# A change to a kernel

A Trainium2 kernel in raw Bass. Each change is traced through the code before it is run; then its result is given, and at the end why.

## The inputs

From the reference program:

~~~python
D_MODEL = 1024
BATCH = 1
SEQ = 2048
DEPTH = 1
HEAD_DIM = 64
N_HEADS_A = 8
N_HEADS_B = 8
WIDTH_A = N_HEADS_A * HEAD_DIM
WIDTH_B = N_HEADS_B * HEAD_DIM
MIX_WIDTH = WIDTH_A + WIDTH_B
IN_SIZES = (WIDTH_A, WIDTH_A, WIDTH_A, WIDTH_B, WIDTH_B, WIDTH_B, MIX_WIDTH)
IN_COLS = sum(IN_SIZES)
DILATED_CONFIGS = ((128, 1), (512, 4), (2048, 16))
BLK = 128
N_BUCKETS = 32
MAX_DISTANCE = 2048
LN_EPS = 1e-5
DEEPNORM_ALPHA = (2.0 * DEPTH) ** 0.25
DEEPNORM_BETA = (8.0 * DEPTH) ** -0.25
kernel_name = "hybrid_dilated_stickbreaking_deepnorm"
_drawn_inputs = setup_inputs
def setup_inputs(seed: int = 0) -> dict:
    key = jax.random.key(seed)
    ks = jax.random.split(key, 10)
    x = jax.random.normal(ks[0], (BATCH, SEQ, D_MODEL), jnp.float32)
    ln0_g = 1.0 + 0.02 * jax.random.normal(ks[1], (D_MODEL,), jnp.float32)
    ln0_b = 0.02 * jax.random.normal(ks[2], (D_MODEL,), jnp.float32)
    col_scale = np.ones((IN_COLS,), np.float32)
    offs = np.concatenate([[0], np.cumsum(IN_SIZES)])
    col_scale[offs[2]:offs[3]] = DEEPNORM_BETA
    col_scale[offs[5]:offs[6]] = DEEPNORM_BETA
    w_in = (jax.random.normal(ks[3], (DEPTH, D_MODEL, IN_COLS), jnp.float32)
            * (D_MODEL ** -0.5) * jnp.asarray(col_scale))
    w_out = (jax.random.normal(ks[4], (DEPTH, MIX_WIDTH, D_MODEL), jnp.float32)
             * (MIX_WIDTH ** -0.5) * DEEPNORM_BETA)
    b_out = 0.02 * jax.random.normal(ks[5], (DEPTH, D_MODEL), jnp.float32)
    ln_g = 1.0 + 0.02 * jax.random.normal(ks[6], (DEPTH, D_MODEL), jnp.float32)
    ln_b = 0.02 * jax.random.normal(ks[7], (DEPTH, D_MODEL), jnp.float32)
    rel_bias = 0.5 * jax.random.normal(ks[8], (N_BUCKETS, N_HEADS_A), jnp.float32)
    return {"x": x, "ln0_g": ln0_g, "ln0_b": ln0_b, "w_in": w_in, "w_out": w_out,
            "b_out": b_out, "ln_g": ln_g, "ln_b": ln_b, "rel_bias": rel_bias}
def setup_inputs(seed=0):
    import zlib
    import numpy as np
    out = dict(_drawn_inputs(seed))
    spreads = {}
    factors = {'ln0_b': 2.73, 'b_out': 3.228, 'ln_g': 2.74, 'ln_b': 2.868, 'rel_bias': 8.0}
    for name, (base, spread) in spreads.items():
        noise = np.random.default_rng([zlib.crc32(name.encode()), seed]).standard_normal(out[name].shape)
        drawn = base * np.exp(spread * noise) if base else spread * noise
        out[name] = __import__('jax').numpy.asarray(drawn.astype(out[name].dtype))
    for name, factor in factors.items():
        out[name] = (out[name] * factor).astype(out[name].dtype)
    return out
~~~

## The kernel

This version passes the check below. Parts that the changes do not touch are left out, as marked.

~~~python
from contextlib import ExitStack
import numpy as np
import concourse.bass as bass
from concourse import mybir
F32 = mybir.dt.float32
F32R = mybir.dt.float32r
ALU = mybir.AluOpType
ACT = mybir.ActivationFunctionType
T = 2048
D = 1024
DH = 64
HEADS = 8
WIDTH = HEADS * DH
# ... lines 14 to 17 left out
TB = T // P
CH = 512
NCH = T // CH
# ... lines 21 to 25 left out
TOE = 3 * P
# ... lines 27 to 67 left out
class Memory:
    def __init__(self, nc, stack):
        self.nc, self.stack = nc, stack
        self.semaphores = []
    def sb(self, name, shape, dtype=F32):
        return self.stack.enter_context(self.nc.sbuf_tensor(name, shape, dtype))
    def ps(self, name, shape=(P, CH)):
        return self.stack.enter_context(self.nc.psum_tensor(name, list(shape), F32))
    def ring(self, name, n, shape, dtype=F32):
        return [self.sb(f"{name}{i}", shape, dtype) for i in range(n)]
    def banks(self, name, n):
# ... lines 79 to 81 left out
    def sem(self, name):
        self.semaphores.append(self.stack.enter_context(self.nc.semaphore(name)))
# ... lines 84 to 89 left out
def front_phase(nc, block, x, w_tiles, ln_g, ln_b, rel_bias, onehot, toe_d, qk_hi_d, qk_lo_d, gate_d, va_d, dv_d,
                vend_d, wa_d, h_d, toe_moves, ident, mv, rstd, h_hi, h_lo):
    toe_sent, toe_spread, toe_stored = toe_moves
    LEAD = 3
    STEPS = NCH * KD
# ... lines 95 to 115 left out
    with ExitStack() as stack:
        m = Memory(nc, stack)
# ... lines 118 to 131 left out
        tp = m.banks("ln_tp", T_SLOTS)
        acc = m.banks("proj", ACC_SLOTS)
        vtp = m.banks("vtp", V_SLOTS)
# ... lines 135 to 142 left out
        full_done, hi_done, lo_done = m.sem("h_full_done"), m.sem("h_hi_done"), m.sem("h_lo_done")
# ... lines 144 to 172 left out
        def store(sp, n):
# ... lines 174 to 179 left out
            if kind == "qk":
                sp.dma_start(qk_hi_d[row:row + P, cols], hi).then_inc(done, 16)
                sp.dma_start(qk_lo_d[row:row + P, cols], lo).then_inc(done, 16)
            elif kind == "gate":
                sp.dma_start(gate_d[row:row + P, cols], lo).then_inc(done, 16)
# ... lines 185 to 187 left out
            else:
                src = st[n % ST_SLOTS][:].rearrange("p (b h x) -> p b h x", b=QB, h=2)
                for hh in range(2):
                    for dst in (va_d[0][2 * j + hh, :, ch * QB:(ch + 1) * QB, :],
                                va_d[1][2 * j + hh, :, ch, :].rearrange("(b p) x -> p b x", p=P),
                                va_d[2][2 * j + hh, cols, :].rearrange("(b p) x -> p b x", p=P)):
# ... lines 194 to 204 left out
        @block.sync
        def _(sp):
# ... lines 207 to 226 left out
            def store_h(i):
                sp.wait_ge(lo_done, STEPS)
# ... lines 229 to 275 left out
        @block.gpsimd
        def _(pool):
# ... lines 278 to 280 left out
            pool.memset(ident[:], 0.0).then_inc(ident_step, 1)
            pool.wait_ge(ident_step, 1)
            pool.affine_select(out=ident[:], in_=ident[:], compare_op=ALU.not_equal, fill=1.0,
                               base=0, pattern=[[-1, P]], channel_multiplier=1) \
                .then_inc(ident_step, 1)
            for n in range(TB):
                pool.wait_ge(mv_done, n + 1)
                pool.tensor_scalar(rstd[:, n:n + 1], mv[:, n, 1:2], EPS, None, ALU.add) \
                    .then_inc(var_done, 1)
                pool.wait_ge(var_done, n + 1)
                pool.tensor_tensor(rstd[:, n:n + 1], rstd[:, n:n + 1], neg_half[:], ALU.pow) \
# ... lines 292 to 297 left out
            for first_of in range(0, len(PAIRED), X_SLOTS):
# ... lines 299 to 303 left out
                for i, (c, h) in enumerate(some):
                    pool.dma_start(toe_d[c, h:h + 2, :, :].rearrange("h p u -> p h u"),
                                   x_sb[i][:, 0:2 * TOE].rearrange("p (h u) -> p h u", h=2)).then_inc(toe_stored, 16)
                pool.wait_ge(toe_stored, 16 * (first_of + len(some)))
        @block.tensor
        def _(pe):
            def transposes(s):
# ... lines 311 to 313 left out
                if s >= T_SLOTS:
                    pe.wait_ge(lo_done, s - T_SLOTS + 1)
                for j in range(QB):
                    last = pe.transpose(tp[s % T_SLOTS][:, j * P:(j + 1) * P],
                                        x_sb[(QB * g + j) % X_SLOTS][:, k * P:(k + 1) * P], ident[:])
# ... lines 319 to 333 left out
            def transpose_values(n):
# ... lines 335 to 340 left out
                for b in range(QB):
                    last = pe.transpose(vtp[v % V_SLOTS][:, b * P:(b + 1) * P],
                                        tin[v % 2][:, b * P:(b + 1) * P], ident[:])
# ... lines 344 to 347 left out
            for s in range(STEPS):
                g, k = divmod(s, KD)
                pe.wait_ge(lo_done, s + 1)
# ... lines 351 to 360 left out
            for n in range(MAIN, len(GROUPS)):
# ... lines 362 to 375 left out
                if n == VB_LAST + 2:
                    pe.wait_ge(vend_done, 4 * NCH)
                    for j in range(4):
                        last = pe.transpose(tp[0][0:2 * TB, j * P:(j + 1) * P],
                                            vend[:, j, :, :].rearrange("p a b -> p (a b)"), ident[:])
                    last.then_inc(vend_tp, 1)
        @block.scalar
        def _(act):
            with nc.allow_non_contiguous_dma("two short vectors"):
                act.dma_start(g_col[:], ln_g.rearrange("(k p) -> p k", p=P)).then_inc(col_loaded, 16)
                act.dma_start(b_col[:], ln_b.rearrange("(k p) -> p k", p=P)).then_inc(col_loaded, 16)
# ... lines 387 to 461 left out
        @block.vector
        def _(dve):
            def moments(n):
# ... lines 465 to 470 left out
                dve.bn_aggr(mv[:, n, :], stats[n % 2][:]).then_inc(mv_done, 1)
            def normalise(n):
                dve.wait_ge(rstd_done, n + 1)
                dve.tensor_scalar(x_sb[n % X_SLOTS][:], x_sb[n % X_SLOTS][:], mv[:, n, 0:1],
                                  rstd[:, n:n + 1], ALU.subtract, ALU.mult).then_inc(xh_done, 1)
# ... lines 476 to 479 left out
            def low_h(s):
                g, k = divmod(s, KD)
                dve.wait_ge(hi_done, s + 1)
                dve.tensor_tensor(h_lo[g][:, k, :], tp[s % T_SLOTS][:], h_hi[g][:, k, :].bitcast(F32),
                                  ALU.subtract).then_inc(lo_done, 1)
# ... lines 485 to 572 left out
class StickEnd:
    def __init__(self, close, stored, banks, results, values):
        self.close, self.stored = close, stored
        self.banks, self.results = banks, results
        self.values = values
class HeadTiles:
    QK_LOADS = 5
    FIRST_LOADS = 2 * QK_LOADS
    def __init__(self, nc, stack, h_hi, h_lo):
        m = Memory(nc, stack)
# ... lines 583 to 588 left out
    def add_odd(self, nc, stack):
        m = Memory(nc, stack)
        for tiles, name in ((self.k_both, "k_both"), (self.q_hi2, "q_hi2"), (self.q_lo0, "q_lo0")):
            tiles.append(m.sb(name, [P, T], F32R)[:])
    def add_ordered(self, nc, stack, tail):
        m = Memory(nc, stack)
        self.k_res = {1: m.sb("k_res4", [P, T], F32R)}
        self.q_hi_res = {1: m.sb("q_hi_res4", [P, T], F32R), 2: tail.q_hi_res16}
        self.q_lo_res = {1: m.sb("q_lo_res4", [P, T], F32R), 2: tail.q_lo_res16}
# ... lines 598 to 607 left out
    def load_qk(self, sp, qk_hi_d, qk_lo_d, head, par, loaded, cols=slice(0, T)):
        q, k = head * DH, head * DH + WIDTH
        for tile, half, src, row in ((self.k_both, 0, qk_hi_d, k), (self.k_both, DH, qk_lo_d, k),
                                     (self.q_hi2, 0, qk_hi_d, q), (self.q_hi2, DH, qk_hi_d, q),
                                     (self.q_lo0, 0, qk_lo_d, q)):
            sp.dma_start(tile[par][half:half + DH, cols].bitcast(F32), src[bass.ds(row, DH), cols]) \
                .then_inc(loaded, 16)
    def load_bias(self, sp, toe_d, head, par):
        for c in range(3):
            flat = toe_d[c, bass.ds(head, 1), :, :].rearrange("o a b -> o (a b)")
            band = flat[:, P - 1:P - 1 + P * (TOE - 1)].rearrange("o (i u) -> (o i) u", u=TOE - 1)
            sp.dma_start(self.bias[par][:, c, :], band[:, 0:2 * P]).then_inc(self.bias_loaded[par], 16)
def stick_phase(nc, block, front, heads, a_stored, y_stored, h_hi, h_lo, wa_d, h_d, qk_hi_d, qk_lo_d, gate_d, dv_d, vend_d,
                toe_d, selector, mask, ident, y_d):
    QB_STEPS = NCH * (NCH + 1) // 2 * QB
    UNITS = [(h, g, c) for h in range(HEADS) for g in range(NCH) for c in range(g, -1, -1)]
    STEPS = len(UNITS) * QB
# ... lines 625 to 664 left out
    with ExitStack() as stack:
        m = Memory(nc, stack)
# ... lines 667 to 690 left out
        z_ps, t_ps, o_ps = m.banks("z_ps", Z_SLOTS), m.banks("wt_ps", T_SLOTS), m.banks("o_ps", 2)
        acc = m.banks("proj_a", 2)
# ... lines 693 to 701 left out
        t_done, hi_done, lo_done = m.sem("wt_done"), m.sem("wt_hi_done"), m.sem("wt_lo_done")
        av_done, low_copied, sum_done, y_done = (m.sem("b_av_done"), m.sem("o_low_copied"),
                                                 m.sem("y_sum_done"), m.sem("b_y_done"))
        def store_y(sp, n):
            h, g = divmod(n, NCH)
            sp.wait_ge(y_done, n + 1)
            sp.dma_start(y_d[WIDTH + h * DH:WIDTH + (h + 1) * DH, g * CH:(g + 1) * CH], y_sum[n % 2][:]) \
                .then_inc(y_stored[n % 2], 16)
        def store_a(sp, a):
# ... lines 711 to 714 left out
            if kind == "qk":
                sp.dma_start(qk_hi_d[row:row + P, cols], hi).then_inc(a_stored[a % 2], 16)
                sp.dma_start(qk_lo_d[row:row + P, cols], lo).then_inc(a_stored[a % 2], 16)
            else:
                sp.dma_start(gate_d[row:row + P, cols], lo).then_inc(a_stored[a % 2], 16)
# ... lines 720 to 722 left out
        @block.sync
        def _(sp):
            def load_k(h, c):
# ... lines 726 to 729 left out
                sp.dma_start(k_both[h % 2][0:DH, cols].bitcast(F32), qk_hi_d[row:row + DH, cols]) \
                    .then_inc(k_loaded[h % 2][c], 16)
                sp.dma_start(k_both[h % 2][DH:P, cols].bitcast(F32), qk_lo_d[row:row + DH, cols]) \
                    .then_inc(k_loaded[h % 2][c], 16)
            def load_q(n):
# ... lines 735 to 738 left out
                for dst, src in ((q_hi2[n % Q_SLOTS][0:DH, :], qk_hi_d), (q_hi2[n % Q_SLOTS][DH:P, :], qk_hi_d),
                                 (q_lo0[n % Q_SLOTS][0:DH, :], qk_lo_d)):
# ... lines 741 to 753 left out
            def load_gate(n):
# ... lines 755 to 757 left out
                sp.dma_start(gate[n % 2][:], gate_d[WIDTH + h * DH:WIDTH + (h + 1) * DH, g * CH:(g + 1) * CH]) \
# ... lines 759 to 770 left out
            def load_first(upto):
# ... lines 772 to 775 left out
                heads.load_qk(sp, qk_hi_d, qk_lo_d, 0, 0, heads.first_loaded, cols)
            def load_first_bias():
                heads.load_bias(sp, toe_d, 0, 0)
# ... lines 779 to 835 left out
        @block.gpsimd
        def _(pool):
# ... lines 838 to 841 left out
            for n in range(GROUPS):
                if n == FIRST_FREE:
                    pool.wait_ge(a_done, A_TILES * (NCH - 1))
                    heads.set_zeros(pool, heads.q_lo0[0])
# ... lines 846 to 851 left out
        @block.tensor
        def _(pe):
# ... lines 854 to 867 left out
            def transpose_block(n):
# ... lines 869 to 871 left out
                if n >= T_SLOTS:
                    pe.wait_ge(lo_done, n - T_SLOTS + 1)
                for i in range(first_block(n), QB):
                    last = pe.transpose(t_ps[n % T_SLOTS][:, i * P:(i + 1) * P],
                                        W[(QB * u + i) % W_SLOTS][:, j * P:(j + 1) * P], ident[:])
                last.then_inc(t_done, 1)
            def values(n):
# ... lines 879 to 891 left out
                pe.wait_ge(lo_done, n + 1)
# ... lines 893 to 925 left out
        @block.scalar
# ... lines 927 to 966 left out
        @block.vector
        def _(dve):
# ... lines 969 to 983 left out
            def low_part(n):
# ... lines 985 to 988 left out
                dve.tensor_tensor(WT_lo[n % PART_SLOTS][:, cols], t_ps[n % T_SLOTS][:, cols],
                                  WT_hi[n % PART_SLOTS][:, cols].bitcast(F32), ALU.subtract).then_inc(lo_done, 1)
# ... lines 991 to 1020 left out
    return StickEnd(close, stored, [(w_done, STEPS), (lo_done, STEPS), (a_second, A_GROUPS)], (sum_done, GROUPS),
                    (av_done, QB_STEPS * (HEADS - 1)))
def dilated_phase(nc, block, stick, heads, tail, w_out, qk_hi_d, qk_lo_d, gate_d, va_d, toe_d, ident, y_d):
    TURN_HEADS = 2
    PAIRS = HEADS // TURN_HEADS
    NTILE = TB
# ... lines 1027 to 1044 left out
    STEPS = TURN_HEADS * NB
    OBANKS = 3 * NTILE // 4
# ... lines 1047 to 1052 left out
    BANKS_AFTER = [[bank for bank in range(OBANKS)
                    if bank in [bank_of(t[0], t[1]) for t in bunch if t[1] % 4 == 3]] for bunch, _ in BUNCHES]
    with ExitStack() as stack:
        m = Memory(nc, stack)
# ... lines 1057 to 1059 left out
        heads.add_odd(nc, stack)
        k_both, q_hi2, q_lo0, bias = heads.k_both, heads.q_hi2, heads.q_lo0, heads.bias
# ... lines 1062 to 1064 left out
        heads.add_ordered(nc, stack, tail)
        v = [m.sb("va0", [P, TB, 2 * DH], F32R), m.sb("va1", [P, TB, 2 * DH], F32R), va2]
        rows, moved, gate, y_pos, term = tail.rows, tail.moved, tail.gate, tail.y_pos, tail.term
        neg_m, diff, weight, den, factor = tail.neg_m, tail.diff, tail.weight, tail.den, tail.factor
        s_ps, t_ps = m.banks("s_ps", 2), m.banks("pt_ps", 2)
        o_ps, y_ps = m.banks("oa_ps", 2), m.banks("y_ps", 2)
        move_d = [nc.dram_tensor(f"move{i}_d", [T, ROW], F32) for i in range(2)]
        qk_loaded, bias_loaded = heads.qk_loaded, heads.bias_loaded
        v_loaded = m.sems("va_loaded", 3)
        ordered, pool_passed = m.sem("a_ordered"), m.sem("a_pool_passed")
        gate_loaded, rows_back = tail.gate_loaded, tail.rows_back
        s_done, min_done, exp_done = m.sem("s_done"), m.sem("min_done"), m.sem("exp_done")
        pt_done, hi_done, lo_done = m.sem("pt_done"), m.sem("pt_hi_done"), m.sem("pt_lo_done")
        pv_done, low_copied, rows_done = m.sem("pv_done"), m.sem("oa_low_copied"), m.sem("rows_done")
# ... lines 1079 to 1081 left out
        small, diff_done, weigh_done = m.sem("small_step"), m.sem("diff_done"), m.sem("weigh_done")
# ... lines 1083 to 1089 left out
        tail.all_rows_back, tail.all_gates_loaded = MOVES * HEADS, 16 * PAIRS
        def run_turns(eng, one_step):
            for s in range(STEPS):
                one_step(0, None, s)
            with eng.Fori(1, PAIRS) as it:
                for s in range(STEPS):
                    one_step(it, it - 1, s)
            for s in range(STEPS, STEPS + LAG_O):
                one_step(PAIRS - 1, None, s)
        @block.sync
        def _(sp):
            def load_values(head, c):
                src = va_d[c][bass.ds(head, 1), :, :, :] if c < 2 else va_d[c][bass.ds(head, 1), :, :]
# ... lines 1103 to 1105 left out
            def finish(pair):
                for ch in range(NCH):
                    sp.wait_ge(gated, 2 + at(pair, NCH, ch + 1))
                    sp.dma_start(y_d[bass.ds(pair * P, P), ch * CH:(ch + 1) * CH],
                                 gate[:, ch * CH:(ch + 1) * CH]).then_inc(y_stored, 16)
                sp.wait_ge(y_stored, at(pair, 16 * NCH, 16 * NCH))
            def load_gate(pair):
                sp.dma_start(gate[:], gate_d[bass.ds(pair * P, P), :]).then_inc(gate_loaded, 16)
            def load_head(it, par):
                if par == 1:
                    if not (isinstance(it, int) and it == 0):
                        sp.wait_ge(min_done, 2 + at(it, STEPS, 0))
                else:
                    sp.wait_ge(min_done, 2 + at(it, STEPS, -NB))
                heads.load_qk(sp, qk_hi_d, qk_lo_d, at(it, 2, par), par, qk_loaded[par])
                heads.load_bias(sp, toe_d, at(it, 2, par), par)
            def rows_of(it, par, c):
                sp.wait_ge(rows_done, 2 + at(it, 2 * OBANKS, par * OBANKS + bank_of(c, NTILE - 1) + 1))
# ... lines 1124 to 1137 left out
            def head(it, par, last=False):
# ... lines 1139 to 1150 left out
                if last:
                    tail.load_ahead(sp, w_out, y_d)
# ... lines 1153 to 1170 left out
            with sp.Fori(1, PAIRS - 1) as it:
                head(it, 0)
                head(it, 1)
            head(PAIRS - 1, 0)
            head(PAIRS - 1, 1, last=True)
        @block.tensor
        def _(pe):
# ... lines 1178 to 1180 left out
            for semaphore, count in stick.banks:
                pe.wait_ge(semaphore, count)
            pe.sem_inc(min_done, 2)
            pe.sem_inc(lo_done, 2)
            pe.sem_inc(rows_done, 2)
            def scores(it, b):
                par, bunch = b // NB, BUNCHES[b % NB][0]
                if b % NB == 0:
                    first = isinstance(it, int) and it == 0
                    if first:
                        pe.wait_ge(heads.zeros_set, par + 1)
                    if first and par == 0:
                        pe.wait_ge(heads.first_loaded, 16 * HeadTiles.FIRST_LOADS)
# ... lines 1194 to 1198 left out
                pe.wait_ge(min_done, at(it, STEPS, b + 1))
                for c, idx, r, n, nk, col in bunch:
# ... lines 1201 to 1206 left out
                    if c > 0 and not in_place:
                        q_hi, q_lo, q = heads.q_hi_res[c], heads.q_lo_res[c], slice(idx * P, (idx + 1) * P)
                    if c == 1 and not in_place:
                        keys, k = heads.k_res[c], slice((idx - nk + 1) * P, (idx + 1) * P)
# ... lines 1211 to 1214 left out
            def transpose_weights(it, b):
                width = BUNCHES[b % NB][1]
                pe.wait_ge(exp_done, NEG_SLOTS + at(it, STEPS, b + 1))
                pe.wait_ge(lo_done, at(it, STEPS, b + 1))
                for col in range(0, width, P):
                    last = pe.transpose(t_ps[b % 2][:, col:col + P], prob[b % SCORE_SLOTS][:, col:col + P], ident[:])
                last.then_inc(pt_done, 1)
            def values(it, b):
# ... lines 1223 to 1225 left out
                pe.wait_ge(lo_done, 2 + at(it, STEPS, b + 1))
                for c, idx, r, n, nk, col in bunch:
                    bank = par * OBANKS + bank_of(c, idx)
                    if idx == 0:
                        pe.wait_ge(v_loaded[c], at(it, 32 * V_LOADS[c], 16 * V_LOADS[c] * (par + 1)))
                    if idx % 4 == 0:
                        pe.wait_ge(rows_done, at(it, 2 * OBANKS, bank + 1))
# ... lines 1233 to 1239 left out
            def transpose_pair(pair):
                pe.wait_ge(merged, 1 + at(pair, 2, 2))
                for ch in range(NCH):
                    pe.wait_ge(gated, at(pair, NCH, ch + 1))
                    for j in range(4):
                        last = pe.transpose(y_ps[ch % 2][:, j * P:(j + 1) * P],
                                            y_pos[:, ch * 4 + j, :], ident[:])
# ... lines 1247 to 1257 left out
        @block.scalar
        def _(act):
            act.sem_inc(exp_done, NEG_SLOTS)
            act.sem_inc(low_copied, 2)
            def weights(it, b):
                par, bunch = b // NB, BUNCHES[b % NB][0]
                act.wait_ge(min_done, 2 + at(it, STEPS, b + 1))
# ... lines 1265 to 1275 left out
            def copy_low(it, par, bank, b):
                n = par * OBANKS + bank
                act.wait_ge(pv_done, PART_SLOTS + at(it, STEPS, b + 1))
                act.wait_ge(rows_done, at(it, 2 * OBANKS, n + 1))
# ... lines 1280 to 1298 left out
        @block.vector
        def _(dve):
            dve.sem_inc(gated, 2)
            def minima(it, b):
# ... lines 1303 to 1315 left out
                last.then_inc(min_done, 1)
            def low_part(it, b):
# ... lines 1318 to 1320 left out
                dve.tensor_tensor(PT_lo[b % PART_SLOTS][:, 0:width], t_ps[b % 2][:, 0:width],
                                  PT_hi[b % PART_SLOTS][:, 0:width].bitcast(F32), ALU.subtract).then_inc(lo_done, 1)
            def add_halves(it, par, bank, b):
                n = par * OBANKS + bank
                dve.wait_ge(low_copied, 2 + at(it, 2 * OBANKS, n + 1))
                src = o_ps[n % 2][:].rearrange("p (i a d) -> p i a d", i=4, a=2)
                c, quad = ORDER[bank // 4], bank % 4
                dve.tensor_tensor(rows[par][:, c, 4 * quad:4 * quad + 4, 0:DH], src[:, :, 0, :],
                                  o_low[n % 2][:], ALU.add).then_inc(rows_done, 1)
# ... lines 1330 to 1342 left out
            def weigh_sums(it, par):
# ... lines 1344 to 1351 left out
                dve.tensor_tensor(factor[:], weight[:], den[:, 0, :].unsqueeze(1).broadcast_to([P, 3, NTILE]),
                                  ALU.mult).then_inc(weigh_done, 1)
# ... lines 1354 to 1377 left out
        @block.gpsimd
        def _(pool):
            def merge(it, par):
                h = at(it, 2, par)
                pool.wait_ge(weigh_done, h + 1)
# ... lines 1383 to 1389 left out
                        pool.tensor_tensor(out, src, share, ALU.mult).then_inc(pool_step, 1)
                    else:
                        pool.tensor_tensor(term[:], src, share, ALU.mult).then_inc(pool_step, 1)
                        pool.wait_ge(pool_step, h * 4 + 2 * c)
                        last = pool.tensor_tensor(out, out, term[:], ALU.add)
                        if c == 1:
                            last.then_inc(pool_step, 1)
                            pool.wait_ge(pool_step, h * 4 + 3)
                        else:
                            last.then_inc(merged, 1)
            def order(it, par):
                turn, other = (it, 0) if par == 1 else (at(it, 1, -1), 1)
                pool.wait_ge(qk_loaded[par], at(it, 16 * HeadTiles.QK_LOADS, 16 * HeadTiles.QK_LOADS * par))
                for c in ORDER[:2]:
                    through = max(n for n in range(NB) if BUNCHES[n][0][0][0] == c) + 1
                    pool.wait_ge(s_done, at(turn, STEPS, other * NB + through))
                    pool.sem_inc(pool_passed, 1)
                    heads.order(pool, c, par, ordered)
            pool.sem_inc(merged, 1)
            for semaphore, count in stick.stored:
                pool.wait_ge(semaphore, count)
            heads.set_zeros(pool, heads.q_lo0[1])
            pool.wait_ge(heads.zeros_set, 2)
            order(0, 1)
            merge(0, 0)
            order(1, 0)
            with pool.Fori(1, PAIRS - 1) as it:
                merge(it - 1, 1)
                order(it, 1)
                merge(it, 0)
                order(at(it, 1, 1), 0)
            merge(PAIRS - 2, 1)
            order(PAIRS - 1, 1)
# ... lines 1423 to 1428 stand in the diff
    K_AHEAD = 4
    def __init__(self, nc, stack, h_hi, h_lo):
        m = Memory(nc, stack)
        self.rows = m.ring("rows", 2, [P, 3, TB, ROW])
        self.moved = m.sb("moved", [P, 2, TB, ROW])
        self.y_pos = m.sb("y_pos", [P, TB, P])
        self.term = m.sb("term", [P, TB, DH])
        self.gate = m.sb("gate_a", [P, T])
        self.neg_m = m.sb("neg_m", [P, TB])
        self.diff, self.weight, self.den, self.factor = (m.sb(name, [P, 3, TB])
                                                         for name in ("diff", "weight", "den", "factor"))
        self.q_hi_res16, self.q_lo_res16 = m.sb("q_hi_res16", [P, T], F32R), m.sb("q_lo_res16", [P, T], F32R)
        hi, lo = h_hi[:].rearrange("p k c -> p (k c)"), h_lo[:].rearrange("p k c -> p (k c)")
        self.wo_hi = [hi[:, i * D:(i + 1) * D] for i in range(self.AHEAD)]
        self.wo_lo = [hi[:, (self.AHEAD + i) * D:(self.AHEAD + i + 1) * D] for i in range(self.AHEAD)]
        tokens = self.FIRST * P
        self.y_raw, self.y_hi, self.y_lo = (
            tile[:, 0:self.K_AHEAD * tokens].rearrange("p (k t) -> p k t", t=tokens)
            for tile in (self.q_hi_res16, lo, self.q_lo_res16))
        mid = (KD - 1 - self.K_AHEAD) * tokens
        self.mid_hi, self.mid_lo = (
            lo[:, self.K_AHEAD * tokens + i * mid:self.K_AHEAD * tokens + (i + 1) * mid]
            .rearrange("p (k t) -> p k t", t=tokens) for i in range(2))
        self.wo_raw = [self.rows[0][:].rearrange("p c n x -> p (c n x)")[:, i * D:(i + 1) * D] for i in range(self.RAW)]
        self.rows_back, self.gate_loaded = m.sem("rows_back"), m.sem("gate_a_loaded")
        self.raw_loaded, self.y_loaded = m.sems("wo_raw_loaded", self.RAW), m.sem("y_ahead_loaded")
        self.ahead_hi, self.ahead_done = m.sem("ahead_hi"), m.sem("ahead_done")
    def load_wo(self, sp, i, w_out):
        k = self.K_ORDER[i]
        sp.dma_start(self.wo_raw[i % self.RAW], w_out[k * P:(k + 1) * P, :]).then_inc(self.raw_loaded[i % self.RAW], 16)
    def load_ahead(self, sp, w_out, y_d):
        k = self.K_ORDER[0]
        sp.dma_start(self.y_raw.bitcast(F32), y_d[k * P:(k + self.K_AHEAD) * P, 0:self.FIRST * P]
                     .rearrange("(k p) t -> p k t", p=P)).then_inc(self.y_loaded, 16)
        for i in range(self.RAW):
            self.load_wo(sp, i, w_out)
    def split_ahead(self, pool):
        pool.wait_ge(self.y_loaded, 16)
        pool.tensor_copy(self.y_hi, self.y_raw.bitcast(F32)).then_inc(self.ahead_hi, 1)
        pool.wait_ge(self.ahead_hi, 1)
        pool.tensor_tensor(self.y_lo, self.y_raw.bitcast(F32), self.y_hi.bitcast(F32), ALU.subtract) \
            .then_inc(self.ahead_done, 1)
        for i in range(self.AHEAD):
            pool.wait_ge(self.raw_loaded[i], 16)
            pool.tensor_copy(self.wo_hi[i], self.wo_raw[i]).then_inc(self.ahead_hi, 1)
# ... lines 1474 to 1480 stand in the diff
    LOADED = [k for k in range(KD) if k != LAST_K]
    MIDDLE = K_ORDER[K_AHEAD:-1]
    ORDINARY = KD - AHEAD
    TRANSPOSED = {3: (0, 1), 4: (2, 3)}
    Y_SLOTS = 2
    with ExitStack() as stack:
        m = Memory(nc, stack)
        wo_hi = m.sb("wo_hi", [P, ORDINARY, D], F32R)
        wo_lo = m.sb("wo_lo", [P, ORDINARY, D], F32R)
        y3_hi, y3_lo = m.sb("y3_hi", [P, T], F32R), m.sb("y3_lo", [P, T], F32R)
        mid_raw = m.sb("y_mid", [P, len(MIDDLE), FIRST * P])
        mid_hi, mid_lo = tail.mid_hi, tail.mid_lo
        y_sb = m.ring("y_sb", Y_SLOTS, [P, len(LOADED), P])
        y_hi = m.ring("y_hi", Y_SLOTS, [P, len(LOADED), P], F32R)
        y_lo = m.ring("y_lo", Y_SLOTS, [P, len(LOADED), P], F32R)
        g_res, b_res = m.sb("g_res", [P, D]), m.sb("b_res", [P, D])
        stats = m.ring("stats4_", 2, [P, 12])
        mv = m.ring("mv4_", 2, [P, 2])
        rstd = m.ring("rstd4_", 2, [P, 1])
        neg_half = m.sb("neg_half4", [P, 1])
        rows, moved, gate = tail.rows[1], tail.moved, tail.gate
        neg_m, diff, weight, den, factor = tail.neg_m, tail.diff, tail.weight, tail.den, tail.factor
        free = [tile[:].rearrange("p a b c -> p (a b c)") for tile in (tail.rows[0], tail.rows[1])]
        g_row, b_row = (free[0][:, i * D:(i + 1) * D] for i in range(2))
        base = [free[1][:, i * D:(i + 1) * D] for i in range(FIRST)]
        res = [moved[:].rearrange("p a b c -> p (a b c)")[:, i * D:(i + 1) * D] for i in range(2)]
        u = [tail.y_pos[:].rearrange("p a b -> p (a b)")[:, i * D:(i + 1) * D] for i in range(2)]
        b_out_row = tail.term[:].rearrange("p a b -> p (a b)")
        acc = m.banks("out_ps", FIRST * HALVES)
        y_ps = m.banks("y3_ps", 2)
        mid_loaded, y_loaded = m.sem("y_mid_loaded"), m.sems("y4_loaded", Y_SLOTS)
        x_loaded = m.sems("x4_loaded", FIRST)
        res_rows_loaded, out_rows_loaded = m.sem("res_rows_loaded"), m.sem("out_rows_loaded")
        rows_scaled, rows_ready, neg_half_set = m.sem("rows_scaled"), m.sem("rows_ready"), m.sem("neg_half4_set")
        least_step, diff_done, exp_done = m.sem("least4_step"), m.sem("diff4_done"), m.sem("exp4_done")
        sums_step, weigh_done, merge_step, merged = (m.sem("sums4_step"), m.sem("weigh4_done"), m.sem("merge4_step"),
                                                     m.sem("merged4"))
        y3_transposed, gated, y3_hi_done, y3_split = (m.sem("y3_transposed"), m.sem("gated4"), m.sem("y3_hi_done"),
                                                      m.sem("y3_split"))
        mid_hi_done, mid_split = m.sem("y_mid_hi_done"), m.sem("y_mid_split")
        wo_hi_done, wo_split = m.sem("wo_hi_done"), m.sem("wo_split")
        y_hi_done, y_split = m.sem("y_hi_done"), m.sem("y_split")
        base_step, base_done = m.sem("base_step"), m.sem("base_done")
        mm_done, sum_done, stats_done, mv_done = (m.sem("out_mm_done"), m.sem("u_done"),
                                                  m.sem("stats4_done"), m.sem("mv4_done"))
# ... lines 1526 to 1532 stand in the diff
            return (wo_hi, wo_lo)[part][:, i - AHEAD, :]
        def y_of(part, n, k):
            if k == LAST_K:
                return (y3_hi, y3_lo)[part][:, n * P:(n + 1) * P]
            if n >= FIRST:
                return (y_hi, y_lo)[part][n % Y_SLOTS][:, LOADED.index(k), :]
            tile, first = ((mid_hi, mid_lo)[part], MIDDLE[0]) if k in MIDDLE else ((tail.y_hi, tail.y_lo)[part], K_ORDER[0])
            return tile[:, k - first, n * P:(n + 1) * P]
        @block.sync
        def _(sp):
            def load_y(n):
                if n >= FIRST + Y_SLOTS:
                    sp.wait_ge(y_split, n - FIRST - Y_SLOTS + 1)
                slot, cols = n % Y_SLOTS, slice(n * P, (n + 1) * P)
                for first, end in ((0, LAST_K), (LAST_K + 1, KD)):
                    at_k = LOADED.index(first)
                    sp.dma_start(y_sb[slot][:, at_k:at_k + end - first, :],
                                 y_d[first * P:end * P, cols].rearrange("(k p) t -> p k t", p=P)).then_inc(y_loaded[slot], 16)
            def load_x(n):
                if n >= FIRST:
                    sp.wait_ge(sum_done, HALVES * (n - FIRST + 1))
                sp.dma_start(base[n % FIRST], x[n * P:(n + 1) * P, :]).then_inc(x_loaded[n % FIRST], 16)
            def store(n):
                sp.wait_ge(res_done, n + 1)
                sp.dma_start(out[n * P:(n + 1) * P, :], res[n % 2]).then_inc(stored[n % 2], 16)
            sp.dma_start(mid_raw[:], y_d[MIDDLE[0] * P:(MIDDLE[-1] + 1) * P, 0:FIRST * P]
                         .rearrange("(k p) t -> p k t", p=P)).then_inc(mid_loaded, 16)
            for i in range(RAW, KD):
                if i - RAW < AHEAD:
                    sp.wait_ge(tail.ahead_done, i - RAW + 2)
                else:
                    sp.wait_ge(wo_split, i - RAW - AHEAD + 1)
                tail.load_wo(sp, i, w_out)
            for row, src in ((g_res, ln0_g), (b_res, ln0_b)):
                sp.dma_start(row[:], src.partition_broadcast(P)).then_inc(res_rows_loaded, 16)
            sp.wait_ge(merged, 1)
            sp.dma_start(b_out_row, b_out.partition_broadcast(P)).then_inc(res_rows_loaded, 16)
            for n in range(FIRST):
                load_x(n)
            for n in range(FIRST, FIRST + Y_SLOTS):
                load_y(n)
            sp.wait_ge(wo_split, ORDINARY)
            for row, src in ((g_row, ln_g), (b_row, ln_b)):
                sp.dma_start(row, src.partition_broadcast(P)).then_inc(out_rows_loaded, 16)
            for n in range(TB):
                if n + FIRST < TB:
                    load_x(n + FIRST)
                if n + FIRST + Y_SLOTS < TB:
                    load_y(n + FIRST + Y_SLOTS)
                store(n)
            for i in range(2):
# ... lines 1584 to 1592 stand in the diff
                share = factor[:, c, :].unsqueeze(2).broadcast_to([P, TB, DH])
                if c == 0:
                    pool.tensor_tensor(y_pos, src, share, ALU.mult).then_inc(merge_step, 1)
                else:
                    pool.tensor_tensor(term, src, share, ALU.mult).then_inc(merge_step, 1)
                    pool.wait_ge(merge_step, 2 * c)
                    pool.tensor_tensor(y_pos, y_pos, term, ALU.add).then_inc(merge_step if c == 1 else merged, 1)
                    if c == 1:
                        pool.wait_ge(merge_step, 3)
            for n in range(TB):
                pool.wait_ge(mv_done, n + 1)
                pool.tensor_scalar(rstd[n % 2][:], mv[n % 2][:, 1:2], EPS, None, ALU.add).then_inc(var_done, 1)
                pool.wait_ge(var_done, n + 1)
                pool.tensor_tensor(rstd[n % 2][:], rstd[n % 2][:], neg_half[:], ALU.pow).then_inc(rstd_done, 1)
        @block.tensor
        def _(pe):
            def products(n, i):
                k = K_ORDER[i]
                for half in range(HALVES):
                    if i == 0 and n >= FIRST:
                        pe.wait_ge(sum_done, HALVES * (n - FIRST) + half + 1)
                    cols = slice(half * CH, (half + 1) * CH)
                    for a, (y, w) in enumerate(((0, 0), (0, 1), (1, 0))):
                        last = pe.matmul(acc[(n % FIRST) * HALVES + half][:], y_of(y, n, k), wo(w, i)[:, cols],
                                         start=(i, a) == (0, 0), stop=(i, a) == (KD - 1, 2))
                    if i == KD - 1:
                        last.then_inc(mm_done, 1)
            def transpose_last(ch):
                pe.wait_ge(merged, 1)
                if ch >= 2:
                    pe.wait_ge(gated, ch - 1)
                for j in range(QB):
                    last = pe.transpose(y_ps[ch % 2][:, j * P:(j + 1) * P], tail.y_pos[:, ch * QB + j, :], ident[:])
                last.then_inc(y3_transposed, 1)
            for i, k in enumerate(K_ORDER):
                if i < AHEAD:
                    pe.wait_ge(tail.ahead_done, i + 2)
                else:
                    pe.wait_ge(wo_split, i - AHEAD + 1)
                if k == MIDDLE[0]:
                    pe.wait_ge(mid_split, 1)
# ... lines 1634 to 1639 stand in the diff
            for n in range(FIRST, TB):
                pe.wait_ge(y_split, n - FIRST + 1)
                pe.wait_ge(y3_split, n // QB + 1)
                for i in range(KD):
                    products(n, i)
        @block.scalar
        def _(act):
            def high_wo(i):
                act.wait_ge(tail.raw_loaded[i % RAW], 16 * (i // RAW + 1))
                act.activation(wo(0, i), tail.wo_raw[i % RAW], ACT.Copy).then_inc(wo_hi_done, 1)
            def high_last(ch):
                act.wait_ge(gated, ch + 1)
                cols = slice(ch * CH, (ch + 1) * CH)
                act.activation(y3_hi[:, cols], gate[:, cols], ACT.Copy).then_inc(y3_hi_done, 1)
            def high_y(n):
                slot = n % Y_SLOTS
                act.wait_ge(y_loaded[slot], 32 * ((n - FIRST) // Y_SLOTS + 1))
# ... lines 1657 to 1662 stand in the diff
            high_wo(3)
            act.wait_ge(mid_loaded, 16)
            act.activation(mid_hi, mid_raw[:], ACT.Copy).then_inc(mid_hi_done, 1)
            for i in range(4, KD):
                high_wo(i)
            for ch in range(NCH):
                high_last(ch)
            act.wait_ge(res_rows_loaded, 16 * 3)
            for row in (g_res, b_res):
                act.activation(row[:], row[:], ACT.Copy, scale=ALPHA).then_inc(rows_scaled, 1)
            for n in range(FIRST, TB):
                high_y(n)
        @block.vector
        def _(dve):
            def stat(c, k):
                t = rows[:, 0, :, :] if c == 0 else moved[:, c - 1, :, :]
                return t[:, :, DH + k]
            def weigh_maxima():
                dve.wait_ge(tail.rows_back, tail.all_rows_back)
                dve.tensor_tensor(neg_m[:], stat(0, 0), stat(1, 0), ALU.min).then_inc(least_step, 1)
                dve.wait_ge(least_step, 1)
                dve.tensor_tensor(neg_m[:], neg_m[:], stat(2, 0), ALU.min).then_inc(least_step, 1)
                dve.wait_ge(least_step, 2)
                for c in range(3):
                    last = dve.tensor_tensor(diff[:, c, :], neg_m[:], stat(c, 0), ALU.subtract)
                last.then_inc(diff_done, 1)
            def weigh_sums():
                dve.wait_ge(exp_done, 1)
                for c in range(3):
                    last = dve.tensor_tensor(den[:, c, :], weight[:, c, :], stat(c, 1), ALU.mult)
                last.then_inc(sums_step, 1)
                dve.wait_ge(sums_step, 1)
                dve.tensor_tensor(neg_m[:], den[:, 0, :], den[:, 1, :], ALU.add).then_inc(sums_step, 1)
# ... lines 1696 to 1700 left out
                dve.tensor_tensor(factor[:], weight[:], den[:, 0, :].unsqueeze(1).broadcast_to([P, 3, TB]),
                                  ALU.mult).then_inc(weigh_done, 1)
            def split_wo(i):
                dve.wait_ge(wo_hi_done, i - AHEAD + 1)
                dve.tensor_tensor(wo(1, i), tail.wo_raw[i % RAW], wo(0, i).bitcast(F32), ALU.subtract).then_inc(wo_split, 1)
            def gate_last(ch):
                if ch == 0:
                    dve.wait_ge(tail.gate_loaded, tail.all_gates_loaded)
# ... lines 1709 to 1720 left out
            def make_base(n):
                b = base[n % FIRST]
                dve.wait_ge(x_loaded[n % FIRST], 16 * (n // FIRST + 1))
                dve.scalar_tensor_tensor(b, b, mv_all[:, n, 0:1], g_res[:], ALU.subtract, ALU.mult).then_inc(base_step, 1)
                dve.wait_ge(base_step, n + 1)
                dve.scalar_tensor_tensor(b, b, rstd_all[:, n:n + 1], b_res[:], ALU.mult, ALU.add).then_inc(base_done, 1)
            def add_base(n):
# ... lines 1728 to 1739 left out
                dve.bn_aggr(mv[n % 2][:], stats[n % 2][:]).then_inc(mv_done, 1)
            def normalise(n):
# ... lines 1742 to 1747 left out
                dve.scalar_tensor_tensor(r, u[n % 2], mv[n % 2][:, 0:1], g_row, ALU.subtract, ALU.mult) \
                    .then_inc(norm_step, 1)
                dve.wait_ge(norm_step, n + 1)
                dve.scalar_tensor_tensor(r, r, rstd[n % 2][:], b_row, ALU.mult, ALU.add).then_inc(res_done, 1)
# ... lines 1752 to 1781 left out
def build(nc, x, ln0_g, ln0_b, w_tiles, w_out, b_out, ln_g, ln_b, rel_bias, onehot, selector, mask, out):
    toe_d = nc.dram_tensor("toe_d", [3, HEADS, P, TOE], F32)
    qk_hi_d = nc.dram_tensor("qk_hi_d", [4 * WIDTH, T], F32)
    qk_lo_d = nc.dram_tensor("qk_lo_d", [4 * WIDTH, T], F32)
    gate_d = nc.dram_tensor("gate_d", [2 * WIDTH, T], F32)
    va_d = [nc.dram_tensor("va1_d", [HEADS, P, TB, 2 * DH], F32), nc.dram_tensor("va4_d", [HEADS, CH, NCH, 2 * DH], F32),
            nc.dram_tensor("va16_d", [HEADS, T, 2 * DH], F32)]
    dv_d = nc.dram_tensor("dv_d", [T, HEADS, 2 * DH], F32)
    vend_d = nc.dram_tensor("vend_d", [TB, HEADS, 2, DH], F32)
    y_d = nc.dram_tensor("y_d", [2 * WIDTH, T], F32)
    wa_d = nc.dram_tensor("wa_d", [A_TILES, 2, P, KD, P], F32)
    h_d = nc.dram_tensor("h_d", [2, 2, P, KD, CH], F32)
    with ExitStack() as stack:
        ident = stack.enter_context(nc.sbuf_tensor("ident", [P, P], F32))
        mv = stack.enter_context(nc.sbuf_tensor("mv", [P, TB, 2], F32))
        rstd = stack.enter_context(nc.sbuf_tensor("rstd", [P, TB], F32))
        toe_moves = Memory(nc, stack).sems("toe_moves", 3)
        with ExitStack() as held:
            h_hi = [held.enter_context(nc.sbuf_tensor("h_hi0", [P, KD, CH], F32R))]
            h_lo = [held.enter_context(nc.sbuf_tensor("h_lo0", [P, KD, CH], F32R))]
            with nc.Block() as block:
                with ExitStack() as mixing:
                    h_hi.append(mixing.enter_context(nc.sbuf_tensor("h_hi1", [P, KD, CH], F32R)))
                    h_lo.append(mixing.enter_context(nc.sbuf_tensor("h_lo1", [P, KD, CH], F32R)))
                    with ExitStack() as front:
                        front_hi = h_hi + [front.enter_context(nc.sbuf_tensor(f"h_hi{ch}", [P, KD, CH], F32R)) for ch in (2, 3)]
                        front_lo = h_lo + [front.enter_context(nc.sbuf_tensor(f"h_lo{ch}", [P, KD, CH], F32R)) for ch in (2, 3)]
                        front_end = front_phase(nc, block, x, w_tiles, ln0_g, ln0_b, rel_bias, onehot, toe_d, qk_hi_d, qk_lo_d,
                                                gate_d, va_d, dv_d, vend_d, wa_d, h_d, toe_moves, ident, mv, rstd, front_hi,
                                                front_lo)
                    heads = HeadTiles(nc, held, h_hi[0], h_lo[0])
                    between = Memory(nc, held)
                    a_stored, b_stored = between.sems("a_stored", 2), between.sems("b_y_stored", 2)
# ... lines 1815 to 1822 stand in the diff
    w = np.concatenate(cols, axis=1).reshape(KD, P, len(TILES), P)
    return np.ascontiguousarray(np.asarray(x)[0]), np.ascontiguousarray(w.transpose(2, 1, 0, 3))
def kernel(x, ln0_g, ln0_b, w_in, w_out, b_out, ln_g, ln_b, rel_bias):
    from concourse import bacc
    from concourse.bass_utils import run_bass_kernel_spmd
    x2, w_tiles = lay_out(x, w_in)
    arrays = {
        "in_x": x2, "in_ln0_g": np.asarray(ln0_g), "in_ln0_b": np.asarray(ln0_b),
        "in_w_tiles": w_tiles, "in_w_out": np.ascontiguousarray(np.asarray(w_out)[0]),
        "in_b_out": np.ascontiguousarray(np.asarray(b_out)[0]),
        "in_ln_g": np.ascontiguousarray(np.asarray(ln_g)[0]),
        "in_ln_b": np.ascontiguousarray(np.asarray(ln_b)[0]),
        "in_rel_bias": np.asarray(rel_bias),
        "in_onehot": bucket_onehot(), "in_selector": block_selector(), "in_mask": stick_mask(),
    }
    nc = bacc.Bacc("TRN2", target_bir_lowering=False, num_devices=1)
    args = [nc.dram_tensor(name, a.shape, mybir.dt.from_np(a.dtype), kind="ExternalInput").ap()
            for name, a in arrays.items()]
    out = nc.dram_tensor("out_dram", (T, D), F32, kind="ExternalOutput").ap()
    build(nc, *args, out)
    result = run_bass_kernel_spmd(nc, [arrays], core_ids=[0])
    return np.asarray(result.results[0]["out_dram"]).reshape(1, T, D)
~~~

## The check

Each version is built for the chip and then run in the instruction-level simulator with its race detector on. The run must end, and the outputs must be finite and agree with the reference within bounds. A version can fail by a data race, a semaphore race, a deadlock, NaN or inf, wrong values, a read of memory that it has not written, or a refusal by the build. The simulator fills memory that was never written with NaN and refuses most reads of bytes that still belong to an earlier tile. The race detector takes semaphore waits and drains, with what follows from them, as order. Queue order serves between TensorE's matmuls and transposes, except in the row-tile case below; on another engine it does not order a compute instruction's write after an earlier compute instruction's read, whatever the distance. It also counts as data races, when nothing orders them, two engines on one PSUM bank and 32-partition quadrant, reads included; two matmuls from different row tiles of one tiling mode into one bank and quadrant; and two Pool instructions in which different Q7 cores both read or both write the same 16 partitions, the cores being counted from each operand's start partition. A wait on an engine's compute instruction covers its earlier compute instructions. Most reads of SBUF or PSUM bytes last written under another tensor's name are refused, padding included.

## Change 1, to the kernel above

~~~diff
--- before.py
+++ after.py
@@ -1423,6 +1423,7 @@
             merge(PAIRS - 1, 0)
             pool.wait_ge(s_done, STEPS * (PAIRS - 1) + NB + 4)
             tail.split_ahead(pool)
+    return [(min_done, 2 + STEPS * PAIRS), (lo_done, 2 + STEPS * PAIRS), (rows_done, 2 + 2 * OBANKS * PAIRS)]
 class Tail:
     K_ORDER = (4, 5, 6, 7, 0, 1, 2, 3)
     FIRST, AHEAD, RAW = 3, 2, 3
@@ -1474,7 +1475,7 @@
             pool.wait_ge(self.ahead_hi, i + 2)
             pool.tensor_tensor(self.wo_lo[i], self.wo_raw[i], self.wo_hi[i].bitcast(F32), ALU.subtract) \
                 .then_inc(self.ahead_done, 1)
-def output_phase(nc, tail, x, mv_all, rstd_all, y_d, w_out, ident, ln0_g, ln0_b, b_out, ln_g, ln_b, out):
+def output_phase(nc, block, banks, tail, x, mv_all, rstd_all, y_d, w_out, ident, ln0_g, ln0_b, b_out, ln_g, ln_b, out):
     FIRST, AHEAD, RAW, K_ORDER, K_AHEAD = tail.FIRST, tail.AHEAD, tail.RAW, tail.K_ORDER, tail.K_AHEAD
     HALVES = D // CH
     LAST_K = K_ORDER[-1]
@@ -1526,7 +1527,6 @@
         var_done, rstd_done, norm_step, res_done = (m.sem("var4_done"), m.sem("rstd4_done"),
                                                     m.sem("norm_step"), m.sem("res_done"))
         stored = m.sems("out_stored", 2)
-        block = stack.enter_context(nc.Block())
         def wo(part, i):
             if i < AHEAD:
                 return (tail.wo_hi, tail.wo_lo)[part][i]
@@ -1584,9 +1584,9 @@
                 sp.wait_ge(stored[i], 16 * TB // 2)
         @block.gpsimd
         def _(pool):
+            pool.wait_ge(weigh_done, 1)
             pool.memset(neg_half[:], -0.5).then_inc(neg_half_set, 1)
             pool.wait_ge(neg_half_set, 1)
-            pool.wait_ge(weigh_done, 1)
             y_pos, term = tail.y_pos[:, :, DH:P], tail.term[:]
             for c in range(3):
                 src = rows[:, 0, :, 0:DH] if c == 0 else moved[:, c - 1, :, 0:DH]
@@ -1634,6 +1634,8 @@
                 if k == LAST_K:
                     pe.wait_ge(y3_split, 1)
                 for n in range(FIRST):
+                    if i == 0:
+                        pe.wait_ge(*banks[n])
                     products(n, i)
                 for ch in TRANSPOSED.get(i, ()):
                     transpose_last(ch)
@@ -1657,6 +1659,7 @@
                 if n >= FIRST + Y_SLOTS:
                     act.wait_ge(mm_done, HALVES * (n - Y_SLOTS + 1))
                 act.activation(y_hi[slot][:], y_sb[slot][:], ACT.Copy).then_inc(y_hi_done, 1)
+            act.wait_ge(*banks[2])
             high_wo(2)
             act.wait_ge(diff_done, 1)
             act.activation(weight[:], diff[:], ACT.Exp).then_inc(exp_done, 1)
@@ -1815,8 +1818,9 @@
                     stick_end = stick_phase(nc, block, front_end, heads, a_stored, b_stored, h_hi, h_lo, wa_d, h_d, qk_hi_d,
                                             qk_lo_d, gate_d, dv_d, vend_d, toe_d, selector, mask, ident, y_d)
                 tail = Tail(nc, held, h_hi[0], h_lo[0])
-                dilated_phase(nc, block, stick_end, heads, tail, w_out, qk_hi_d, qk_lo_d, gate_d, va_d, toe_d, ident, y_d)
-            output_phase(nc, tail, x, mv, rstd, y_d, w_out, ident, ln0_g, ln0_b, b_out, ln_g, ln_b, out)
+                banks = dilated_phase(nc, block, stick_end, heads, tail, w_out, qk_hi_d, qk_lo_d, gate_d, va_d, toe_d, ident,
+                                      y_d)
+                output_phase(nc, block, banks, tail, x, mv, rstd, y_d, w_out, ident, ln0_g, ln0_b, b_out, ln_g, ln_b, out)
 def lay_out(x, w_in):
     w = np.asarray(w_in)[0]
     cols = [w[:, c:c + tiles * P] for _, c, _, tiles in SEGMENTS]
~~~

### Trace

1. Hunks in order.
- `dilated_phase` returns three (semaphore, count) pairs.
- `output_phase` takes `block` and `banks`.
- Its own `nc.Block()` goes, and with it the boundary before it.
- Pool's `weigh_done` wait moves ahead of the `neg_half` memset.
- PE waits `banks[n]` before `acc[2n]`, `acc[2n+1]`.
- ACT waits `banks[2]` before `high_wo(2)`.
- `build` calls both phases in one block.

2. Final counts. PE adds 2 to `min_done`, `lo_done` and `rows_done` at the start. `scores` waits `at(it, STEPS, b + 1)` on `min_done`, and one increment follows per step. `PAIRS` is 8/2 = 4, so the last values are 2+4·STEPS twice. `add_halves` increments once per bank, 2·OBANKS per pair, with OBANKS = 3·16/4 = 12. The last value is 2+24·4 = 98. All three totals can be reached.

3. PSUM. Dilated order is `s_ps` 0–1, `t_ps` 2–3, `o_ps` 4–5, `y_ps` 6–7. Output order is `acc` 0–5, `y3_ps` 6–7. Trip n=0 takes banks 0–1 after the last `min_done`; `scores` reuses an `s_ps` slot on that semaphore too. Trip n=1 takes 2–3 after the last `lo_done`, whose subtract reads `PT_hi`. Trip n=2 takes 4–5 after `rows_done` 98, itself after `low_copied`. The Trainium skill says two engines on one bank and quadrant collide, reads included; each pair is separated here. Later trips n≥3 use `sum_done`.

4. Banks 6–7. `transpose_last(0)` waits the output `merged`, which Pool reaches after `weigh_done`, a DVE increment late in its queue. The dilated gating on DVE is earlier in that queue and is covered.

5. ACT writes `wo_hi` over freed dilated tiles. `rows_done` 98 implies the last low copies and values, and hence PE's earlier score reads. `split_wo` follows `wo_hi_done`, so `wo_lo` inherits it. `y3_hi` comes later on ACT.

6. Does DVE overwrite `factor` while Pool's `merge(PAIRS - 1, 0)` still reads it? `weigh_sums` waits `exp_done`; ACT's Exp stands after `high_wo(2)`, which waits `raw_loaded[2]`. That DMA fills `rows[0]`, the tile which merge reads as `src`. The guard before `load_ahead` is among left-out lines, but that DMA already had to follow the merge inside the old block. The chain merge, raw load, ACT, Exp, DVE therefore replaces the boundary.

7. `neg_half`: the memset now follows `weigh_done`, after all DVE row sums, so former readers of those bytes are finished. Pool's later writes to `rstd[n % 2]` follow `mv_done`.

8. SP. The first output DMA fills `mid_raw` with no printed wait. Its source is `y_d` rows 0–383, pairs 0–2, and `finish` waits `y_stored` in full for each. The destination is 3·384·4 = 4608 bytes, placed after `wo_hi`, `wo_lo`, `y3_hi`, `y3_lo`: 24+24+8+8 = 64 KiB from the base. In the dilated phase printed tiles are 24 KiB odd, 24 KiB ordered and 16 KiB of `va0` and `va1`, with unlisted tiles possibly before, between and after.

9. Can a dilated reader still be active there? `ORDER[:2]` drives `heads.order` for classes 1 and 2, so class 0 runs last, and SP's `rows_of` waits may stop before it. If `mid_raw` lies over `k_res4`, the ordered queries or `va1`, the readers are finished by then; over `va0` or `prob` they need not be. The deciding lines, 1057–1059, 1062–1064 and SP's ending at 1153–1170, are left out, so no collision can be derived.

10. Other SP loads: i=3 and 4 wait `ahead_done` 2 and 3; i=5 to 7 wait `wo_split` 1 to 3, after ACT's `banks[2]`. `g_res` follows them, `base` follows `merged`, and `y_sb` follows too.

11. Semaphores: `banks` is waited after the dilated stack exits. The stick phase's returned semaphores are likewise waited after its stack, so their numbers evidently stay distinct while needed. No wait forms a cycle: every `banks` producer precedes output work in its queue.

12. Forecast: the arithmetic, PSUM handover and `factor` chain close. The riskiest access is the `mid_raw` DMA, whose placement and preceding SP wait are unprinted; a race there is the main alternative. The printed lines establish no fault, and PE and ACT are guarded by `rows_done` 98. A pass is slightly favoured.

Verdict before the run: it passes the check (chance of passing: 57 in 100).

### Result

The version passed the check.

## Why change 1 passed

A near version failed with a data race:

~~~text
RaceCondition: Single-core race (core 0)
WRITE(neg_half4) without proper synchronization with prior op READ(va1) which is PE instruction #8191, but this WRITE is only synchronized with PE instructions through #8137.
Prior Instruction I-16265 :  PE Matmult out=[dt.float32@oa_ps1_set+384:[[512, 128], [1, 128]]] in=[dt.float32r@va1_set+896:[[2048, 128], [1, 128]], dt.float32r@PT_lo3_set+384:[[512, 128], [1, 128]]] start_tensor_calc=False stop_tensor_calc=True tile_size=(128, 128) tile_position=(0, 0)  update:S[pv_done]++1
Current Instruction I-18771 :  PL Memset out=[dt.float32@neg_half4_set:[[1, 128], [1, 1]]] mode=Const constant=3204448256  update:S[neg_half4_set]++1
~~~

From that version to this one:

~~~diff
--- before.py
+++ after.py
@@ -1585,7 +1585,7 @@
         @block.gpsimd
         def _(pool):
+            pool.wait_ge(weigh_done, 1)
             pool.memset(neg_half[:], -0.5).then_inc(neg_half_set, 1)
             pool.wait_ge(neg_half_set, 1)
-            pool.wait_ge(weigh_done, 1)
             y_pos, term = tail.y_pos[:, :, DH:P], tail.term[:]
             for c in range(3):
~~~

With one block for both phases, output tiles reuse bytes of dilated tiles while dilated instructions may still run. The place that broke in the near version is Pool's first output write, the `neg_half` memset. The message shows it: `WRITE(neg_half4)` against `READ(va1)` by PE matmul I-16265, the memset being ordered with PE only through #8137 while the reader is #8191. In the near version the memset stood before `pool.wait_ge(weigh_done, 1)`, so nothing on Pool covered the last dilated value matmuls.

Here the wait comes first. `weigh_done` is incremented by DVE in `weigh_sums`, after `dve.wait_ge(tail.rows_back, tail.all_rows_back)` and `exp_done`. ACT's Exp stands after `act.wait_ge(*banks[2])`, the full `rows_done` count 2 + 2·12·4 = 98. Each of those row sums waits `low_copied`, and `copy_low` waits `pv_done`, which the message shows the matmul itself incrementing. So the chain matmul, `pv_done`, `low_copied`, `rows_done`, ACT, `exp_done`, DVE, `weigh_done`, Pool orders the read before the write.

The deciding rule is the check's: semaphore waits, with what follows from them, are the order between engines. The Trainium skill likewise says engines synchronize only through semaphores. In the kernel before the change, the memset stood in a separate `nc.Block()`, whose boundary gave that order.

On a chip. No chip run of this version is shown, and a pass in the simulator leaves that open.

The trace in hindsight. Step 7 decided it, naming the moved wait and the freed bytes, though "all DVE row sums" was not carried through to PE's `va1` reads; step 5 has the `rows_done` link. Step 12 instead ranked the `mid_raw` DMA as riskiest. The counts of step 2 hold: 2+4·STEPS for `min_done` and `lo_done`, and 24·4 + 2 = 98 for `rows_done`. Step 8's 4608 bytes (3·384·4) and 64 KiB base recount correctly. Steps 6, 8 and 9 rested on left-out lines; the pass settles their doubts for the simulator only.

To carry over. When two phases are merged into one block, check for each engine that each first write into reused bytes follows a wait or drain reaching the last reader and writer of the old tile on every engine, its own included (TensorE's matmuls and transposes among themselves apart), small constant memsets included.
